# A change to a kernel

A Trainium2 kernel in Tile for eight cores. Each change is traced through the code before it is run; then its result is given, and at the end why.

## The inputs

From the reference program:

~~~python
D_MODEL = 1024
BATCH = 1
SEQ = 256
DEPTH = 1
CHUNK = 64
SB_BLOCK = 128
SB_HEADS = 8
SB_HEAD_DIM = 64
SB_WIDTH = SB_HEADS * SB_HEAD_DIM
RET_HEADS = 8
RET_QK_DIM = 64
RET_V_DIM = 128
RET_QK_WIDTH = RET_HEADS * RET_QK_DIM
RET_V_WIDTH = RET_HEADS * RET_V_DIM
IN_COLS = 3 * SB_WIDTH + 2 * RET_QK_WIDTH + 2 * RET_V_WIDTH
N_BRANCHES = 2
ROPE_BASE = 10000.0
N_GROUPS = 4
EXPERTS_PER_GROUP = 4
N_EXPERTS = N_GROUPS * EXPERTS_PER_GROUP
TOP_K_IN_GROUP = 2
D_FF_EXPERT = 512
EPS = 1e-6
kernel_name = "hybrid_stickbreak_retention_hmoe"
_drawn_inputs = setup_float32
def setup_float32(seed: int = 0) -> dict:
    key = jax.random.key(0)
    ks = jax.random.split(key, 20)
    f32 = jnp.float32
    def w(k, shape, fan_in):
        return jax.random.normal(k, shape, f32) * (fan_in ** -0.5)
    def gain(k, shape):
        return 1.0 + 0.02 * jax.random.normal(k, shape, f32)
    L = DEPTH
    return {
        "x": jax.random.normal(ks[0], (BATCH, SEQ, D_MODEL), f32),
        "norm_mix_g": gain(ks[1], (L, D_MODEL)),
        "w_in": w(ks[2], (L, D_MODEL, IN_COLS), D_MODEL),
        "w_gate": w(ks[3], (L, D_MODEL, N_BRANCHES * D_MODEL), D_MODEL),
        "b_gate": 0.02 * jax.random.normal(ks[4], (L, N_BRANCHES * D_MODEL), f32),
        "w_sb_out": w(ks[5], (L, SB_WIDTH, D_MODEL), SB_WIDTH),
        "w_ret_out": w(ks[6], (L, RET_V_WIDTH, D_MODEL), RET_V_WIDTH),
        "ret_norm_g": gain(ks[7], (L, RET_V_WIDTH)),
        "w_out": w(ks[8], (L, D_MODEL, D_MODEL), D_MODEL),
        "norm_ffn_g": gain(ks[9], (L, D_MODEL)),
        "w_group_router": w(ks[10], (L, D_MODEL, N_GROUPS), D_MODEL),
        "b_group_router": 0.01 * jax.random.normal(ks[11], (L, N_GROUPS), f32),
        "w_expert_router": w(ks[12], (L, D_MODEL, N_EXPERTS), D_MODEL),
        "b_expert_router": 0.01 * jax.random.normal(ks[13], (L, N_EXPERTS), f32),
        "w_exp_gate": w(ks[14], (L, N_EXPERTS, D_MODEL, D_FF_EXPERT), D_MODEL),
        "w_exp_up": w(ks[15], (L, N_EXPERTS, D_MODEL, D_FF_EXPERT), D_MODEL),
        "w_exp_down": w(ks[16], (L, N_EXPERTS, D_FF_EXPERT, D_MODEL), D_FF_EXPERT),
        "norm_final_g": gain(ks[17], (D_MODEL,)),
    }
def setup_float32(seed=0):
    import zlib
    import numpy as np
    out = dict(_drawn_inputs(seed))
    spreads = {}
    factors = {'b_gate': 4.699,
     'ret_norm_g': 22.508,
     'b_group_router': 32.787,
     'b_expert_router': 28.134,
     'norm_final_g': 8.255,
     'norm_ffn_g': 7.38}
    for name, (base, spread) in spreads.items():
        noise = np.random.default_rng([zlib.crc32(name.encode()), seed]).standard_normal(out[name].shape)
        drawn = base * np.exp(spread * noise) if base else spread * noise
        out[name] = __import__('jax').numpy.asarray(drawn.astype(out[name].dtype))
    for name, factor in factors.items():
        out[name] = (out[name] * factor).astype(out[name].dtype)
    return out
def setup_inputs():
    return {k: jnp.asarray(v).astype(jnp.bfloat16) for k, v in setup_float32(0).items()}
~~~

## The kernel

This version passes the check below. Lines that stand in the diff are not repeated here, as marked.

~~~python
# ... lines 1 to 4 stand in the diff
from concourse import mybir
F32 = mybir.dt.float32
F32R = mybir.dt.float32r
BF16 = mybir.dt.bfloat16
ALU = mybir.AluOpType
ACTF = mybir.ActivationFunctionType
AX = mybir.AxisListType
# ... lines 12 to 71 stand in the diff
    for c in range(8):
# ... lines 73 to 133 stand in the diff
        nc.gpsimd.dma_start(gfin[:], ins["norm_final_g"].rearrange("(p j) -> p j", j=8))
        wrb = sb.tile([128, 8, 20], BF16, name="wrb")
        nc.gpsimd.dma_start(wrb[:, :, 0:4], ins["w_group_router"][0].rearrange("(p j) c -> p j c", j=8))
        nc.gpsimd.dma_start(wrb[:, :, 4:20], ins["w_expert_router"][0].rearrange("(p j) c -> p j c", j=8))
        rbb = sb.tile([32, 20], BF16, name="rbb")
# ... lines 139 to 145 stand in the diff
        for q in range(4):
# ... lines 147 to 282 stand in the diff
        nc.scalar.activation(za[:], zp[:], ACTF.Abs)
        nc.scalar.activation(za[:], za[:], ACTF.Exp, scale=-1.0)
# ... lines 285 to 296 stand in the diff
        yssend = sb.tile([128, 128], BF16, name="yssend")
        nc.vector.tensor_copy(yssend[0:64, :], ysp[0:64, :])
        nc.scalar.copy(yssend[64:128, :], ysp2[64:128, :])
        ysall = sb.tile([128, 8, 128], BF16, name="ysall")
        with tc.collective(replica_groups=GROUPS, shared_outs=[ysall[:]], sems=1) as cc:
# ... lines 302 to 362 stand in the diff
        for c in range(8):
            nc.tensor.matmul(ssp[:], onesm[:], hsq[:, c, :], start=c == 0, stop=c == 7)
        hrst = sb.tile([128, 32], F32, name="hrst")
# ... lines 366 to 376 stand in the diff
        lgp = bank(6, [32, 20], name="lgp")
        for c in range(8):
            nc.tensor.matmul(lgp[:], hn[:, c, :], wrf[:, c, :], start=c == 0, stop=c == 7)
        lo = sb.tile([32, 20], F32, name="lo")
        nc.vector.tensor_tensor(out=lo[:], in0=lgp[:], in1=rbb[:], op=ALU.add)
        gm = sb.tile([32, 1], F32, name="gm")
        nc.vector.tensor_reduce(out=gm[:], in_=lo[:, 0:4], axis=AX.X, op=ALU.max)
        ngm = sb.tile([32, 1], F32, name="ngm")
        nc.vector.tensor_scalar(out=ngm[:], in0=gm[:], scalar1=-1.0, scalar2=None, op0=ALU.mult)
        ge = sb.tile([32, 4], F32, name="ge")
        gs = sb.tile([32, 1], F32, name="gs")
        nc.scalar.activation(ge[:], lo[:, 0:4], ACTF.Exp, bias=ngm[:], accum_out=gs[:])
        goff = sb.tile([32, 4], F32, name="goff")
        nc.vector.tensor_scalar(out=goff[:], in0=lo[:, 0:4], scalar1=gm[:], scalar2=-1e30, op0=ALU.is_lt, op1=ALU.mult)
        msk = sb.tile([32, 4, 4], F32, name="msk")
        nc.vector.tensor_tensor(out=msk[:], in0=lo[:, 4:20].rearrange("p (g e) -> p g e", g=4), in1=goff[:].unsqueeze(2).to_broadcast([32, 4, 4]), op=ALU.add)
        mskf = msk[:].rearrange("p g e -> p (g e)")
        top = sb.tile([32, 8], F32, name="top")
        nc.vector.max(top[:], mskf)
        nv1 = sb.tile([32, 1], F32, name="nv1")
        nc.vector.tensor_scalar(out=nv1[:], in0=top[:, 0:1], scalar1=-1.0, scalar2=None, op0=ALU.mult)
        ee = sb.tile([32, 16], F32, name="ee")
        nc.scalar.activation(ee[:], mskf, ACTF.Exp, bias=nv1[:])
        cmb = sb.tile([32, 16], F32, name="cmb")
        s2 = sb.tile([32, 1], F32, name="s2")
        nc.vector.scalar_tensor_tensor(out=cmb[:], in0=mskf, scalar=top[:, 1:2], in1=ee[:], op0=ALU.is_ge, op1=ALU.mult, accum_out=s2[:])
        den = sb.tile([32, 1], F32, name="den")
        nc.vector.tensor_tensor(out=den[:], in0=s2[:], in1=gs[:], op=ALU.mult)
# ... lines 405 to 413 stand in the diff
            cc.wait_inc(recv, inc, acquire=[hall[:]])
        cb = sb.tile([128, 8, 256], BF16, name="cb")
        cT = hall[0:16, :, 256:288]
        yT = [bank(b, [128, 2, 8, 32], name=f"yT{b}") for b in range(4)]
        for pr in range(8):
            cbp = bank(6 + pr % 2, [128, 256], name="cbp")
            nc.tensor.matmul(cbp[:], sel[:, pr, :], cT, start=True, stop=True)
            nc.scalar.copy(cb[:, pr, :], cbp[:])
        hid = []
        for pr in range(9):
            if pr < 8:
                gu = bank(4 + pr % 2, [128, 2, 256], name="gu")
                for u, wt_ in enumerate((wg, wu)):
                    for c in range(8):
                        nc.tensor.matmul(gu[:, u, :], wt_[:, pr, c, :], hall[:, :, c * 32:(c + 1) * 32], start=c == 0, stop=c == 7)
                sl = sb.tile([128, 256], F32, name="sl", tag="sl", bufs=2)
                nc.scalar.activation(sl[:], gu[:, 0, :], ACTF.Silu)
                pu = sb.tile([128, 256], F32, name="pu", tag="pu", bufs=2)
                nc.vector.tensor_tensor(out=pu[:], in0=gu[:, 1, :], in1=sl[:], op=ALU.mult)
                hd = sb.tile([128, 256], BF16, name="hd", tag="hd", bufs=3)
                nc.vector.tensor_tensor(out=hd[:], in0=pu[:], in1=cb[:, pr, :], op=ALU.mult)
                hid.append(hd)
            if pr > 0:
                q = pr - 1
                wdv = wd[:, q, :].rearrange("p (k j) -> p j k", j=8)
                for c in range(8):
                    nc.tensor.matmul(yT[c // 2][:, c % 2].rearrange("p s t -> p (s t)"), wdv[:, c, :], hid[q][:], start=(q == 0 and c % 2 == 0), stop=q == 7, skip_group_check=True)
        ysend = sb.tile([128, 8, 8, 32], BF16, name="ysend")
        for b in range(4):
            dst = ysend[:, :, 2 * b:2 * b + 2, :].rearrange("p s c t -> p c s t")
            if b % 2:
# ... lines 445 to 450 stand in the diff
            inc = cc.remote_dma_broadcast_einops(yred[:], ysend[:].rearrange("p s c t -> p s (c t)"), remote_sem=recv, reduce="R p S f -> S p f", op=ALU.add)
            cc.wait_inc(recv, inc, acquire=[yred[:]], acquire_for_writing=[ysend[:]])
        o = sb.tile([128, 8, 32], F32, name="o")
        of_ = o[:].rearrange("p c t -> p (c t)")
        nc.vector.tensor_tensor(out=of_, in0=hf_, in1=yred[:], op=ALU.add)
        osq = sb.tile([128, 8, 32], F32R, name="osq")
        nc.scalar.activation(osq[:], o[:], ACTF.Square)
        osp = bank(4, [128, 32], name="osp")
        for c in range(8):
            nc.tensor.matmul(osp[:], onesm[:], osq[:, c, :], start=c == 0, stop=c == 7)
        orst = sb.tile([128, 32], F32, name="orst")
        nc.scalar.activation(orst[:], osp[:], ACTF.Ln, scale=1.0, bias=epst[:])
        nc.scalar.activation(orst[:], orst[:], ACTF.Exp, scale=-0.5)
        og = sb.tile([128, 8, 32], F32, name="og")
        nc.vector.tensor_tensor(out=og[:], in0=o[:], in1=gfin[:].unsqueeze(2).to_broadcast([128, 8, 32]), op=ALU.mult)
        ob = sb.tile([128, 8, 32], BF16, name="ob")
        nc.vector.tensor_tensor(out=ob[:], in0=og[:], in1=orst[:].unsqueeze(1).to_broadcast([128, 8, 32]), op=ALU.mult)
        otp = bank(5, [32, 8, 128], BF16, name="otp")
        for c in range(8):
            nc.tensor.transpose(otp[:, c, :], ob[:, c, :], identb)
        fo_ = sb.tile([32, 1024], BF16, name="fo_")
        nc.vector.tensor_copy(fo_[:].rearrange("t (k j) -> t j k", j=8), otp[:])
        fall = sb.tile([32, 8, 1024], BF16, name="fall", tag="big")
        with tc.collective(replica_groups=GROUPS, shared_outs=[fall[:]], sems=1) as cc:
            (recv,) = cc.sems
            inc = cc.remote_dma_broadcast_einops(fall[:], fo_[:], remote_sem=recv, repeat="R p f -> S p R f")
            cc.wait_inc(recv, inc, acquire=[fall[:]])
        nc.sync.dma_start(outs[0][0].rearrange("(r t) n -> t r n", t=32), fall[:])
~~~

## The check

Each version is built for the chip and then run in the instruction-level simulator with its race detector on. The run must end, and the outputs must be finite and agree with the reference within bounds. A version can fail by a data race, a semaphore race, a deadlock, NaN or inf, wrong values, a read of memory that it has not written, or a refusal by the build. The simulator fills memory that was never written with NaN and refuses most reads of bytes that still belong to an earlier tile. Tile gives a tile its slot at its first write; tiles of one tag take their slots in the order in which the code first writes them, while other ready work may be reordered; a deadlock over slots is found when the kernel is built.

## Change 1, to the kernel above

~~~diff
--- before.py
+++ after.py
@@ -1,4 +1,3 @@
-import math
 import ml_dtypes
 import numpy as np
 import concourse.bass as bass
@@ -12,60 +11,46 @@
 GROUPS = [list(range(8))]
 EPS = 1e-6
 ALL8 = ("core_a", "core_b", "hbm")
+LNEXP = "natural_log_exp_and_others"
 def input_shard_spec():
     return {
         "w_sb_out": (None, None, ALL8),
         "w_ret_out": (None, None, ALL8),
-        "w_out": (None, ALL8, None),
         "w_exp_gate": (None, "hbm", None, ("core_a", "core_b")),
         "w_exp_up": (None, "hbm", None, ("core_a", "core_b")),
         "w_exp_down": (None, "hbm", ("core_a", "core_b"), None),
     }
+def _pack(f, dt):
+    fo, cols, off = {}, [], 0
+    for k, v in f.items():
+        fo[k] = (off, off + v.shape[1])
+        off += v.shape[1]
+        cols.append(v)
+    return np.ascontiguousarray(np.concatenate(cols, 1).astype(dt)), fo
 def _tables():
-    f = {}
     half = 32
     inv = 10000.0 ** (-np.arange(half, dtype=np.float32) / half)
     ang = np.arange(256, dtype=np.float32)[None, :] * inv[:, None].astype(np.float32)
     cos, sin = np.cos(ang), np.sin(ang)
     c64 = np.concatenate([cos, cos], 0)
     s64 = np.concatenate([sin, sin], 0)
-    f["cos"] = np.concatenate([c64, c64 * 0.125], 0)
-    f["sin"] = np.concatenate([s64, s64 * 0.125], 0)
+    f = {"cos": np.concatenate([c64, c64 * 0.125], 0), "sin": np.concatenate([s64, s64 * 0.125], 0)}
+    ftab, fo = _pack(f, np.float32)
     s = np.arange(256)[:, None]
     t = np.arange(256)[None, :]
-    dist = np.where(s // 64 <= t // 64, np.abs(t - s), 1e9).astype(np.float32)
-    f["dist"] = np.concatenate([dist[:128, :], dist[128:, 128:]], 1)
-    rot = np.zeros((128, 128), np.float32)
-    swap = np.zeros((128, 128), np.float32)
-    for b in (0, 64):
-        for d in range(32):
-            rot[b + 32 + d, b + d] = -1.0
-            rot[b + d, b + 32 + d] = 1.0
+    dist = np.where(s // 64 <= t // 64, np.abs(t - s), 1e9)
+    swap = np.zeros((128, 128))
     for d in range(128):
         swap[d, (d + 64) % 128] = 1.0
-    f["rot"], f["swap"] = rot, swap
-    f["ident"] = np.eye(128, dtype=np.float32)
-    f["ones"] = np.ones((128, 128), np.float32)
-    f["qs"] = np.where(np.arange(128)[:, None] < 64, 0.125, 1.0).astype(np.float32)
-    fo, cols, off = {}, [], 0
-    for k, v in f.items():
-        fo[k] = (off, off + v.shape[1])
-        off += v.shape[1]
-        cols.append(v)
-    ftab = np.ascontiguousarray(np.concatenate(cols, 1).astype(np.float32))
-    b = {}
     i = np.arange(128)
-    b["ident"] = np.eye(128)
-    b["nmask"] = np.where(i[:, None] < i[None, :], 0.0, -1e30)
-    b["ntri"] = np.where(i[:, None] >= i[None, :], -1.0, 0.0)
-    b["nones"] = -np.ones((128, 128))
-    b["swap"] = swap
-    bo, cols, off = {}, [], 0
-    for k, v in b.items():
-        bo[k] = (off, off + v.shape[1])
-        off += v.shape[1]
-        cols.append(v)
-    btab = np.ascontiguousarray(np.concatenate(cols, 1).astype(ml_dtypes.bfloat16))
+    b = {
+        "nmask": np.where(i[:, None] < i[None, :], 0.0, -1e30),
+        "ntri": np.where(i[:, None] >= i[None, :], -1.0, 0.0),
+        "swap": swap,
+        "dist": np.concatenate([dist[:128, :], dist[128:, 128:]], 1),
+    }
+    btab, bo = _pack(b, ml_dtypes.bfloat16)
+    ident = np.ascontiguousarray(np.eye(128).astype(ml_dtypes.bfloat16))
     lg = np.log(1.0 - 2.0 ** (-5.0 - np.arange(8, dtype=np.float64))).astype(np.float32)
     lgt = np.ascontiguousarray(np.repeat(lg[:, None], 128, 1))
     sel = np.zeros((8, 16, 8, 128), np.float32)
@@ -73,61 +58,61 @@
         for i in range(8):
             sel[c, (c % 2) * 8 + i, i, :] = 1.0
     sel = np.ascontiguousarray(sel.reshape(128, 1024).astype(ml_dtypes.bfloat16))
-    return ftab, fo, btab, bo, lgt, sel
+    return ftab, fo, btab, bo, ident, lgt, sel
 def kernel(tc, ins, outs):
     nc = tc.nc
     PSUM = bass.MemoryType.PSUM
-    ftab, fo, btab, bo, lgt, selt = _tables()
+    ftab, fo, btab, bo, idt, lgt, selt = _tables()
     fdram = nc.inline_tensor(ftab, "ftab")
     bdram = nc.inline_tensor(btab, "btab")
+    idram = nc.inline_tensor(idt, "idt")
     sdram = nc.inline_tensor(selt, "seltab")
     ldram = nc.inline_tensor(lgt, "lgt")
     with tc.tile_pool(name="sb", bufs=1) as sb, tc.tile_pool(name="ps", bufs=1, space=PSUM) as ps:
-        pid = nc.partition_id()
         def bank(i, shape, dt=F32, name=None):
             return ps.tile(shape, dt, tag=f"b{i}", name=name)
-        x = sb.tile([128, 2, 1024], BF16, name="x")
+        x = sb.tile([128, 2, 1024], BF16, name="x", tag="xh")
         for t in range(2):
             nc.sync.dma_start(x[:, t, :], ins["x"][0, t * 128:(t + 1) * 128, :])
+        identt = sb.tile([128, 128], BF16, name="identt")
+        nc.scalar.dma_start(identt[:], idram[:, :])
+        identb = identt[:]
+        nc.scalar.preload_act_table_set(LNEXP)
+        gmix = sb.tile([128, 8], BF16, name="gmix")
+        nc.gpsimd.dma_start(gmix[:], ins["norm_mix_g"][0].rearrange("(p j) -> p j", j=8))
+        spid = nc.sync.partition_id()
         w = sb.tile([128, 8, 832], BF16, name="w")
         win = ins["w_in"][0].rearrange("(p j) c -> p j c", j=8)
         wga = ins["w_gate"][0].rearrange("(p j) c -> p j c", j=8)
+        for i in range(2):
+            nc.sync.dma_start(w[:, :, 64 * i:64 + 64 * i], win[:, :, bass.ds(spid * 64 + 1536 + 512 * i, 64)])
+        for i in range(3):
+            nc.sync.dma_start(w[:, :, 128 + 64 * i:192 + 64 * i], win[:, :, bass.ds(spid * 64 + 512 * i, 64)])
+        for i in range(2):
+            nc.sync.dma_start(w[:, :, 320 + 128 * i:448 + 128 * i], win[:, :, bass.ds(spid * 128 + 2560 + 1024 * i, 128)])
+        ft = sb.tile([128, ftab.shape[1]], F32, name="ft")
+        nc.scalar.dma_start(ft[:], fdram[:, :])
         bt = sb.tile([128, btab.shape[1]], BF16, name="bt")
-        ft = sb.tile([128, ftab.shape[1]], F32, name="ft")
         nc.gpsimd.dma_start(bt[:], bdram[:, :])
-        gmix = sb.tile([128, 8], BF16, name="gmix")
-        nc.gpsimd.dma_start(gmix[:], ins["norm_mix_g"][0].rearrange("(p j) -> p j", j=8))
-        for hf in range(2):
-            js = slice(hf * 4, hf * 4 + 4)
-            for sec in range(5):
-                dst = [0, 64, 128, 448, 512][sec]
-                (nc.sync if sec % 2 else nc.scalar).dma_start(
-                    w[:, js, dst:dst + 64], win[:, js, bass.ds(pid * 64 + sec * 512, 64)])
-            for sec in range(2):
-                (nc.sync if sec % 2 else nc.scalar).dma_start(
-                    w[:, js, 192 + sec * 128:320 + sec * 128], win[:, js, bass.ds(pid * 128 + 2560 + sec * 1024, 128)])
-        nc.gpsimd.dma_start(ft[:], fdram[:, :])
+        gpid = nc.gpsimd.partition_id()
         lg = sb.tile([128, 1], F32, name="lg")
-        nc.gpsimd.dma_start(lg[:], ldram[bass.ds(pid, 1), :].rearrange("a p -> p a"))
-        for hf in range(2):
-            js = slice(hf * 4, hf * 4 + 4)
-            for sec in range(2):
-                (nc.sync if sec % 2 else nc.scalar).dma_start(
-                    w[:, js, 576 + sec * 128:704 + sec * 128], wga[:, js, bass.ds(pid * 128 + sec * 1024, 128)])
+        nc.gpsimd.dma_start(lg[:], ldram[bass.ds(gpid, 1), :].rearrange("a p -> p a"))
         xo = sb.tile([32, 1024], BF16, name="xo")
-        nc.gpsimd.dma_start(xo[:], ins["x"][0, bass.ds(pid * 32, 32), :])
+        nc.gpsimd.dma_start(xo[:], ins["x"][0, bass.ds(gpid * 32, 32), :])
+        gro = sb.tile([128, 1], BF16, name="gro")
+        nc.gpsimd.dma_start(gro[:], ins["ret_norm_g"][0, bass.ds(gpid * 128, 128)].rearrange("(p a) -> p a", a=1))
         bg = sb.tile([128, 2], BF16, name="bg")
         for sec in range(2):
-            nc.gpsimd.dma_start(bg[:, sec:sec + 1], ins["b_gate"][0, bass.ds(pid * 128 + sec * 1024, 128)].rearrange("(p a) -> p a", a=1))
+            nc.gpsimd.dma_start(bg[:, sec:sec + 1], ins["b_gate"][0, bass.ds(gpid * 128 + sec * 1024, 128)].rearrange("(p a) -> p a", a=1))
+        for i in range(2):
+            nc.sync.dma_start(w[:, :, 576 + 128 * i:704 + 128 * i], wga[:, :, bass.ds(spid * 128 + 1024 * i, 128)])
+        wrt = sb.tile([128, 8, 128], BF16, name="wrt")
+        nc.sync.dma_start(wrt[:], ins["w_ret_out"][0].rearrange("(h d) c -> d h c", d=128))
         wsb = sb.tile([128, 8, 128], BF16, name="wsb")
         for q in range(2):
-            nc.gpsimd.dma_start(wsb[q * 64:q * 64 + 64], ins["w_sb_out"][0].rearrange("(h d) c -> d h c", d=64))
-        wrt = sb.tile([128, 8, 128], BF16, name="wrt")
-        nc.sync.dma_start(wrt[:], ins["w_ret_out"][0].rearrange("(h d) c -> d h c", d=128))
-        wo = sb.tile([128, 1024], BF16, name="wo")
-        nc.sync.dma_start(wo[:], ins["w_out"][0])
-        gret8 = sb.tile([8, 128], BF16, name="gret8")
-        nc.gpsimd.dma_start(gret8[:], ins["ret_norm_g"][0].rearrange("(h d) -> h d", d=128))
+            nc.sync.dma_start(wsb[q * 64:q * 64 + 64], ins["w_sb_out"][0].rearrange("(h d) c -> d h c", d=64))
+        wof = sb.tile([128, 8, 1024], BF16, name="wof")
+        nc.sync.dma_start(wof[:], ins["w_out"][0].rearrange("(r p) c -> p r c", p=128))
         gffn = sb.tile([128, 8], BF16, name="gffn")
         nc.gpsimd.dma_start(gffn[:], ins["norm_ffn_g"][0].rearrange("(p j) -> p j", j=8))
         gfin = sb.tile([128, 8], BF16, name="gfin")
@@ -139,7 +124,7 @@
         nc.gpsimd.dma_start(rbb[:, 0:4], ins["b_group_router"][0:1, :].partition_broadcast(32))
         nc.gpsimd.dma_start(rbb[:, 4:20], ins["b_expert_router"][0:1, :].partition_broadcast(32))
         sel = sb.tile([16, 8, 128], BF16, name="sel")
-        nc.gpsimd.dma_start(sel[:].rearrange("p r k -> p (r k)"), sdram[bass.ds(pid * 16, 16), :])
+        nc.gpsimd.dma_start(sel[:].rearrange("p r k -> p (r k)"), sdram[bass.ds(gpid * 16, 16), :])
         wg = sb.tile([128, 8, 8, 128], BF16, name="wg")
         wu = sb.tile([128, 8, 8, 128], BF16, name="wu")
         wd = sb.tile([128, 8, 1024], BF16, name="wd")
@@ -147,136 +132,110 @@
             es = slice(q * 2, q * 2 + 2)
             nc.sync.dma_start(wg[:, es], ins["w_exp_gate"][0, es].rearrange("e (p j) f -> p e j f", j=8))
             nc.sync.dma_start(wu[:, es], ins["w_exp_up"][0, es].rearrange("e (p j) f -> p e j f", j=8))
-        for q in range(2):
-            nc.sync.dma_start(wd[:, q * 4:q * 4 + 4], ins["w_exp_down"][0, q * 4:q * 4 + 4].rearrange("e f n -> f e n"))
+            nc.sync.dma_start(wd[:, es], ins["w_exp_down"][0, es].rearrange("e f n -> f e n"))
         fr = lambda k: ft[:, fo[k][0]:fo[k][1]]
         br = lambda k: bt[:, bo[k][0]:bo[k][1]]
-        identb = br("ident")
-        sqs = sb.tile([128, 1024], F32, name="sqs")
+        ones = sb.tile([128, 128], F32, name="ones")
+        nc.gpsimd.memset(ones[:], 1.0)
+        onesr = sb.tile([128, 128], F32R, name="onesr")
+        nc.gpsimd.tensor_copy(onesr[:], ones[:])
+        onesm = sb.tile([128, 128], F32R, name="onesm")
+        nc.gpsimd.tensor_scalar(out=onesm[:], in0=ones[:], scalar1=1.0 / 1024, scalar2=None, op0=ALU.mult)
+        onesv = sb.tile([128, 128], F32R, name="onesv")
+        nc.gpsimd.tensor_scalar(out=onesv[:], in0=ones[:], scalar1=1.0 / 128, scalar2=None, op0=ALU.mult)
+        nones = sb.tile([128, 128], BF16, name="nones")
+        nc.gpsimd.memset(nones[:], -1.0)
+        swapr = sb.tile([128, 128], F32R, name="swapr")
+        nc.gpsimd.tensor_copy(swapr[:], br("swap"))
+        idf = sb.tile([32, 32], F32, name="idf")
+        nc.gpsimd.tensor_copy(idf[:], identt[0:32, 0:32])
+        epst = sb.tile([128, 1], F32, name="epst")
+        nc.gpsimd.memset(epst[:], EPS)
+        sqs = sb.tile([128, 1024], BF16, name="sqs")
         ss = sb.tile([128, 2], F32, name="ss")
         for t in range(2):
             nc.scalar.activation(sqs[:], x[:, t, :], ACTF.Square, accum_out=ss[:, t:t + 1])
         rstd = sb.tile([128, 2], F32, name="rstd")
-        epst = sb.tile([128, 1], F32, name="epst")
-        nc.vector.memset(epst[:], EPS)
         nc.scalar.activation(rstd[:], ss[:], ACTF.Ln, scale=1.0 / 1024, bias=epst[:])
+        rstd2 = sb.tile([128, 2], F32, name="rstd2")
+        nc.scalar.activation(rstd2[:], rstd[:], ACTF.Exp, scale=-1.0)
         nc.scalar.activation(rstd[:], rstd[:], ACTF.Exp, scale=-0.5)
+        gmixf = sb.tile([128, 8], F32, name="gmixf")
+        nc.vector.tensor_copy(gmixf[:], gmix[:])
         xT = sb.tile([128, 8, 256], F32R, name="xT")
         xv = x[:].rearrange("p t (k j) -> p t j k", j=8)
-        for hj in range(2):
-            xp = bank(hj, [128, 4, 256], BF16, name="xp")
-            for j in range(4):
+        for q in range(4):
+            xp = bank(q, [128, 2, 256], BF16, name="xp")
+            for j in range(2):
                 for t in range(2):
-                    nc.tensor.transpose(xp[:, j, t * 128:(t + 1) * 128], xv[:, t, hj * 4 + j, :], identb)
-            if hj:
-                nc.scalar.copy(xT[:, 4:8, :], xp[:])
+                    nc.tensor.transpose(xp[:, j, t * 128:(t + 1) * 128], xv[:, t, q * 2 + j, :], identb)
+            if q < 3:
+                nc.vector.tensor_tensor(out=xT[:, 2 * q:2 * q + 2, :], in0=xp[:], in1=gmixf[:, 2 * q:2 * q + 2].unsqueeze(2).to_broadcast([128, 2, 256]), op=ALU.mult)
             else:
-                nc.vector.tensor_copy(xT[:, 0:4, :], xp[:])
-        onesr = sb.tile([128, 128], F32R, name="onesr")
-        nc.gpsimd.tensor_copy(onesr[:], fr("ones"))
-        rotr = sb.tile([128, 128], F32R, name="rotr")
-        nc.gpsimd.tensor_copy(rotr[:], fr("rot"))
-        swapr = sb.tile([128, 128], F32R, name="swapr")
-        nc.gpsimd.tensor_copy(swapr[:], fr("swap"))
-        onesm = sb.tile([128, 128], F32R, name="onesm")
-        nc.gpsimd.tensor_scalar(out=onesm[:], in0=fr("ones"), scalar1=1.0 / 1024, scalar2=None, op0=ALU.mult)
+                for j in range(2):
+                    nc.scalar.activation(xT[:, 6 + j, :], xp[:, j, :], ACTF.Copy, scale=gmixf[:, 6 + j:7 + j])
         diag = sb.tile([128, 2, 128], F32R, name="diag")
+        wr = sb.tile([128, 8, 960], F32R, name="wr", tag="big")
+        nc.vector.tensor_copy(wr[:, :, 0:128], w[:, :, 0:128])
+        wsrc = w[:, :, 0:128].rearrange("p j (s h d) -> p j s h d", s=2, h=2)
+        wdst = wr[:, :, 832:960].rearrange("p j (s h d) -> p j s h d", s=2, h=2)
+        for s in range(2):
+            nc.scalar.activation(wdst[:, :, s, 0, :], wsrc[:, :, s, 1, :], ACTF.Copy, scale=-1.0)
+            nc.vector.tensor_copy(wdst[:, :, s, 1, :], wsrc[:, :, s, 0, :])
+        nc.scalar.activation(wr[:, :, 128:192], w[:, :, 128:192], ACTF.Copy, scale=0.125)
+        nc.vector.tensor_copy(wr[:, :, 192:256], w[:, :, 192:256])
+        nc.vector.tensor_copy(wr[:, :, 256:320], w[:, :, 256:320])
         for t in range(2):
-            nc.vector.tensor_scalar(out=diag[:, t, :], in0=fr("ident"), scalar1=rstd[:, t:t + 1], scalar2=None, op0=ALU.mult)
-        rbp = bank(2, [128, 256], name="rbp")
+            nc.vector.tensor_scalar(out=diag[:, t, :], in0=identb, scalar1=rstd[:, t:t + 1], scalar2=None, op0=ALU.mult)
+        nc.vector.tensor_copy(wr[:, :, 320:448], w[:, :, 320:448])
+        nc.scalar.copy(wr[:, :, 448:576], w[:, :, 448:576])
+        def feat(out, lo, n):
+            for j in range(8):
+                nc.tensor.matmul(out, wr[:, j, lo:lo + n], xT[:, j, :], start=j == 0, stop=j == 7)
+        qkp = bank(4, [128, 2, 256], name="qkp")
+        feat(qkp[:, 0, :], 0, 128)
+        feat(qkp[:, 1, :], 832, 128)
+        rbp = bank(5, [128, 256], name="rbp")
         nc.tensor.matmul(rbp[:], onesr[:], diag[:].rearrange("p t n -> p (t n)"), start=True, stop=True)
         rb = sb.tile([128, 256], F32, name="rb")
-        nc.vector.tensor_copy(rb[:], rbp[:])
-        gmixf = sb.tile([128, 8], F32, name="gmixf")
-        nc.vector.tensor_copy(gmixf[:], gmix[:])
-        wr = sb.tile([128, 8, 832], F32R, name="wr", tag="big")
-        for lo, hi in ((0, 576), (576, 832)):
-            for j in range(8):
-                if j % 2 or lo:
-                    nc.scalar.activation(wr[:, j, lo:hi], w[:, j, lo:hi], ACTF.Copy, scale=gmixf[:, j:j + 1])
-                else:
-                    nc.vector.tensor_scalar(out=wr[:, j, lo:hi], in0=w[:, j, lo:hi], scalar1=gmixf[:, j:j + 1], scalar2=None, op0=ALU.mult)
-        qkp = bank(2, [128, 256], name="qkp")
-        skp = bank(3, [128, 256], name="skp")
-        tkp = [bank(4 + t, [128, 320], name=f"tkp{t}") for t in range(2)]
-        gp = [bank(6 + s, [128, 256], name=f"gp{s}") for s in range(2)]
-        for j in range(8):
-            st, sp = j == 0, j == 7
-            nc.tensor.matmul(qkp[:], wr[:, j, 448:576], xT[:, j, :], start=st, stop=sp)
-            nc.tensor.matmul(skp[:], wr[:, j, 0:128], xT[:, j, :], start=st, stop=sp)
-            for t in range(2):
-                nc.tensor.matmul(tkp[t][:], xT[:, j, t * 128:(t + 1) * 128], wr[:, j, 128:448], start=st, stop=sp)
-        for j in range(8):
-            for s in range(2):
-                nc.tensor.matmul(gp[s][:], wr[:, j, 576 + s * 128:704 + s * 128], xT[:, j, :], start=j == 0, stop=j == 7)
-        qk = sb.tile([128, 256], F32R, name="qk")
-        nc.vector.tensor_tensor(out=qk[:], in0=qkp[:], in1=rb[:], op=ALU.mult)
-        sk = sb.tile([128, 256], BF16, name="sk")
-        nc.vector.scalar_tensor_tensor(out=sk[:], in0=skp[:], scalar=fr("qs"), in1=rb[:], op0=ALU.mult, op1=ALU.mult)
-        vr = sb.tile([128, 2, 128], F32R, name="vr")
-        vs = sb.tile([128, 2, 64], BF16, name="vs")
-        nrstd = sb.tile([128, 2], F32, name="nrstd")
-        nc.vector.tensor_scalar(out=nrstd[:], in0=rstd[:], scalar1=-1.0, scalar2=None, op0=ALU.mult)
-        sil = sb.tile([128, 2, 128], F32, name="sil")
-        eg = sb.tile([128, 2, 128], F32, name="eg")
-        for t in range(2):
-            nc.scalar.activation(vr[:, t, :], tkp[t][:, 64:192], ACTF.Copy, scale=rstd[:, t:t + 1])
-            nc.scalar.activation(vs[:, t, :], tkp[t][:, 0:64], ACTF.Copy, scale=rstd[:, t:t + 1])
-            nc.scalar.activation(eg[:, t, :], tkp[t][:, 192:320], ACTF.Exp, scale=nrstd[:, t:t + 1])
-        rotp = bank(0, [128, 256], name="rotp")
-        nc.tensor.matmul(rotp[:], rotr[:], qk[:], start=True, stop=True)
+        nc.scalar.copy(rb[:], rbp[:])
+        dec = sb.tile([128, 384], F32, name="dec")
+        nc.scalar.activation(dec[:], br("dist"), ACTF.Exp, scale=lg[:])
         t1 = sb.tile([128, 256], F32, name="t1")
-        nc.vector.tensor_tensor(out=t1[:], in0=qk[:].bitcast(F32), in1=fr("cos"), op=ALU.mult)
+        nc.vector.tensor_tensor(out=t1[:], in0=qkp[:, 0, :], in1=fr("cos"), op=ALU.mult)
         t2 = sb.tile([128, 256], F32, name="t2")
-        nc.vector.tensor_tensor(out=t2[:], in0=rotp[:], in1=fr("sin"), op=ALU.mult)
+        nc.vector.tensor_tensor(out=t2[:], in0=qkp[:, 1, :], in1=fr("sin"), op=ALU.mult)
         qkr = sb.tile([128, 256], F32R, name="qkr")
         nc.vector.tensor_tensor(out=qkr[:], in0=t1[:], in1=t2[:], op=ALU.add)
-        swp = bank(1, [128, 256], name="swp")
+        decr = sb.tile([128, 384], F32, name="decr")
+        nc.gpsimd.tensor_tensor(out=decr[:, 0:256], in0=dec[:, 0:256], in1=rb[:], op=ALU.mult)
+        nc.gpsimd.tensor_tensor(out=decr[:, 256:384], in0=dec[:, 256:384], in1=rb[:, 128:256], op=ALU.mult)
+        skp = bank(6, [64, 2, 256], name="skp")
+        feat(skp[:, 0, :], 128, 64)
+        feat(skp[:, 1, :], 192, 64)
+        sk = sb.tile([64, 2, 256], BF16, name="sk")
+        nc.vector.tensor_tensor(out=sk[:], in0=skp[:], in1=rb[0:64, :].unsqueeze(1).to_broadcast([64, 2, 256]), op=ALU.mult)
+        swp = bank(0, [128, 256], name="swp")
         nc.tensor.matmul(swp[:], swapr[:], qkr[:], start=True, stop=True)
         krs = sb.tile([64, 256], F32R, name="krs")
         nc.scalar.copy(krs[:], swp[0:64, :])
-        scp = bank(2, [128, 384], name="scp")
+        tkp = bank(7, [128, 2, 256], name="tkp")
+        for t in range(2):
+            for j in range(8):
+                nc.tensor.matmul(tkp[:, t, :], xT[:, j, t * 128:(t + 1) * 128], wr[:, j, 256:512], start=j == 0, stop=j == 7)
+        vr = sb.tile([128, 2, 128], F32R, name="vr")
+        vs = sb.tile([128, 2, 64], BF16, name="vs")
+        scp = bank(1, [128, 384], name="scp")
         nc.tensor.matmul(scp[:, 0:256], krs[:, 0:128], qkr[0:64, :], start=True, stop=True)
         nc.tensor.matmul(scp[:, 256:384], krs[:, 128:256], qkr[0:64, 128:256], start=True, stop=True)
-        dec = sb.tile([128, 384], F32, name="dec")
-        nc.scalar.activation(dec[:], fr("dist"), ACTF.Exp, scale=lg[:])
         sT = sb.tile([128, 384], F32R, name="sT")
-        nc.vector.tensor_tensor(out=sT[:], in0=scp[:], in1=dec[:], op=ALU.mult)
-        yp = bank(0, [128, 2, 128], name="yp")
-        nc.tensor.matmul(yp[:, 0, :], sT[:, 0:128], vr[:, 0, :], start=True, stop=True)
-        nc.tensor.matmul(yp[:, 1, :], sT[:, 128:256], vr[:, 0, :], start=True, stop=False)
-        nc.tensor.matmul(yp[:, 1, :], sT[:, 256:384], vr[:, 1, :], start=False, stop=True)
-        ysq = sb.tile([128, 128], F32, name="ysq")
-        yss = sb.tile([128, 2], F32, name="yss")
+        nc.vector.tensor_tensor(out=sT[:], in0=scp[:], in1=decr[:], op=ALU.mult)
         for t in range(2):
-            nc.scalar.activation(ysq[:], yp[:, t, :], ACTF.Square, accum_out=yss[:, t:t + 1])
-        yrs = sb.tile([128, 2], F32, name="yrs")
-        nc.scalar.activation(yrs[:], yss[:], ACTF.Ln, scale=1.0 / 128, bias=epst[:])
-        nc.scalar.activation(yrs[:], yrs[:], ACTF.Exp, scale=-0.5)
-        nc.vector.tensor_scalar(out=eg[:], in0=eg[:], scalar1=1.0, scalar2=None, op0=ALU.add)
-        nc.vector.reciprocal(eg[:], eg[:])
-        for t in range(2):
-            nc.vector.scalar_tensor_tensor(out=sil[:, t, :], in0=tkp[t][:, 192:320], scalar=rstd[:, t:t + 1], in1=eg[:, t, :], op0=ALU.mult, op1=ALU.mult)
-        ya = sb.tile([128, 2, 128], F32, name="ya")
-        for t in range(2):
-            nc.vector.scalar_tensor_tensor(out=ya[:, t, :], in0=yp[:, t, :], scalar=yrs[:, t:t + 1], in1=sil[:, t, :], op0=ALU.mult, op1=ALU.mult)
-        yTp = bank(1, [128, 256], name="yTp")
-        for t in range(2):
-            nc.tensor.transpose(yTp[:, t * 128:(t + 1) * 128], ya[:, t, :], fr("ident"))
-        yrsend = sb.tile([128, 256], F32R, name="yrsend")
-        nc.vector.tensor_copy(yrsend[:], yTp[:])
-        yrall = sb.tile([128, 8, 256], F32R, name="yrall")
-        with tc.collective(replica_groups=GROUPS, shared_outs=[yrall[:]], sems=1) as cc:
-            (recv,) = cc.sems
-            inc = cc.remote_dma_broadcast_einops(yrall[:], yrsend[:], remote_sem=recv, repeat="R p f -> S p R f")
-            cc.wait_inc(recv, inc, acquire=[yrall[:]])
-        kwp = bank(3, [128, 256], name="kwp")
-        nc.tensor.matmul(kwp[:], br("swap"), sk[:], start=True, stop=True)
-        kT = sb.tile([64, 256], BF16, name="kT")
-        nc.scalar.copy(kT[:], kwp[0:64, :])
-        zp = bank(4, [128, 384], name="zp")
-        nc.tensor.matmul(zp[:, 0:256], kT[:, 0:128], sk[0:64, :], start=True, stop=False, skip_group_check=True)
-        nc.tensor.matmul(zp[:, 256:384], kT[:, 128:256], sk[0:64, 128:256], start=False, stop=False, skip_group_check=True)
+            nc.scalar.activation(vr[:, t, :], tkp[:, t, 64:192], ACTF.Copy, scale=rstd2[:, t:t + 1])
+            nc.vector.tensor_scalar(out=vs[:, t, :], in0=tkp[:, t, 0:64], scalar1=rstd[:, t:t + 1], scalar2=None, op0=ALU.mult)
+        zp = bank(2, [128, 384], name="zp")
+        nc.tensor.matmul(zp[:, 0:256], sk[:, 1, 0:128], sk[:, 0, :], start=True, stop=False, skip_group_check=True)
+        nc.tensor.matmul(zp[:, 256:384], sk[:, 1, 128:256], sk[:, 0, 128:256], start=False, stop=False, skip_group_check=True)
         nc.tensor.matmul(zp[:, 0:128], identb, br("nmask"), start=False, stop=False, skip_group_check=True)
         nc.tensor.matmul(zp[:, 256:384], identb, br("nmask"), start=False, stop=True, skip_group_check=True)
         za = sb.tile([128, 384], F32, name="za")
@@ -285,12 +244,44 @@
         nc.scalar.activation(za[:], za[:], ACTF.Ln, bias=1.0)
         spt = sb.tile([128, 384], BF16, name="spt")
         nc.vector.scalar_tensor_tensor(out=spt[:], in0=zp[:], scalar=0.0, in1=za[:], op0=ALU.max, op1=ALU.add)
+        rgp = bank(3, [128, 256], name="rgp")
+        feat(rgp[:], 448, 128)
+        rgs = sb.tile([128, 256], F32, name="rgs")
+        nc.vector.tensor_tensor(out=rgs[:], in0=rgp[:], in1=rb[:], op=ALU.mult)
+        rgc = sb.tile([128, 256], F32, name="rgc")
+        nc.vector.tensor_scalar(out=rgc[:], in0=rgs[:], scalar1=-80.0, scalar2=None, op0=ALU.max)
+        nc.scalar.activation(rgc[:], rgc[:], ACTF.Exp, scale=-1.0)
+        nc.scalar.activation(rgc[:], rgc[:], ACTF.Ln, bias=1.0)
+        nc.scalar.activation(rgc[:], rgc[:], ACTF.Exp, scale=-1.0)
+        grof = sb.tile([128, 1], F32, name="grof")
+        nc.gpsimd.tensor_copy(grof[:], gro[:])
+        sil = sb.tile([128, 256], F32, name="sil")
+        nc.vector.scalar_tensor_tensor(out=sil[:], in0=rgs[:], scalar=grof[:], in1=rgc[:], op0=ALU.mult, op1=ALU.mult)
+        yp = bank(5, [128, 256], name="yp")
+        nc.tensor.matmul(yp[:], vr[:, 0, :], sT[:, 0:256], start=True, stop=False, skip_group_check=True)
+        nc.tensor.matmul(yp[:, 128:256], vr[:, 1, :], sT[:, 256:384], start=False, stop=True, skip_group_check=True)
+        ysq = sb.tile([128, 256], F32R, name="ysq")
+        nc.scalar.activation(ysq[:], yp[:], ACTF.Square)
+        msp = bank(0, [128, 256], name="msp")
+        nc.tensor.matmul(msp[:], onesv[:], ysq[:], start=True, stop=True)
+        ysc = sb.tile([128, 256], F32, name="ysc")
+        nc.scalar.activation(ysc[:], msp[:], ACTF.Ln, bias=epst[:])
+        nc.scalar.activation(ysc[:], ysc[:], ACTF.Exp, scale=-0.5)
+        yu = sb.tile([128, 256], F32, name="yu")
+        nc.vector.tensor_tensor(out=yu[:], in0=yp[:], in1=sil[:], op=ALU.mult)
+        yrsend = sb.tile([128, 256], F32R, name="yrsend")
+        nc.vector.tensor_tensor(out=yrsend[:], in0=yu[:], in1=ysc[:], op=ALU.mult)
+        yrall = sb.tile([128, 8, 256], F32R, name="yrall")
+        with tc.collective(replica_groups=GROUPS, shared_outs=[yrall[:]], sems=1) as cc:
+            (recv,) = cc.sems
+            inc = cc.remote_dma_broadcast_einops(yrall[:], yrsend[:], remote_sem=recv, repeat="R p f -> S p R f")
+            cc.wait_inc(recv, inc, acquire=[yrall[:]])
         nc.tensor.matmul(zp[:, :], br("ntri"), spt[:], start=False, stop=False, skip_group_check=True)
-        nc.tensor.matmul(zp[:, 128:256], br("nones"), spt[:, 256:384], start=False, stop=True, skip_group_check=True)
+        nc.tensor.matmul(zp[:, 128:256], nones[:], spt[:, 256:384], start=False, stop=True, skip_group_check=True)
         wt = sb.tile([128, 384], BF16, name="wt")
         nc.scalar.activation(wt[:], zp[:], ACTF.Exp)
-        ysp = bank(5, [128, 128], name="ysp")
-        ysp2 = bank(3, [128, 128], name="ysp2")
+        ysp = bank(1, [128, 128], name="ysp")
+        ysp2 = bank(4, [128, 128], name="ysp2")
         nc.tensor.matmul(ysp[0:64, :], vs[:, 0, :], wt[:, 0:128], start=True, stop=True)
         nc.tensor.matmul(ysp2[64:128, :], vs[:, 0, :], wt[:, 128:256], start=True, stop=False)
         nc.tensor.matmul(ysp2[64:128, :], vs[:, 1, :], wt[:, 256:384], start=False, stop=True)
@@ -302,61 +293,62 @@
             (recv,) = cc.sems
             inc = cc.remote_dma_broadcast_einops(ysall[:], yssend[:], remote_sem=recv, repeat="R p f -> S p R f")
             cc.wait_inc(recv, inc, acquire=[ysall[:]])
-        bgn = sb.tile([128, 2], F32, name="bgn")
-        nc.vector.tensor_scalar(out=bgn[:], in0=bg[:], scalar1=-1.0, scalar2=None, op0=ALU.mult)
+        nc.vector.tensor_copy(wr[:, :, 576:704], w[:, :, 576:704])
+        nc.scalar.copy(wr[:, :, 704:832], w[:, :, 704:832])
+        gp = bank(6, [128, 2, 256], name="gp")
+        for s in range(2):
+            feat(gp[:, s, :], 576 + s * 128, 128)
         gt = sb.tile([128, 2, 256], F32, name="gt")
+        nc.vector.tensor_tensor(out=gt[:], in0=gp[:], in1=rb[:].unsqueeze(1).to_broadcast([128, 2, 256]), op=ALU.mult)
+        bgf = sb.tile([128, 2], F32, name="bgf")
+        nc.gpsimd.tensor_copy(bgf[:], bg[:])
         for s in range(2):
-            nc.vector.tensor_tensor(out=gt[:, s, :], in0=gp[s][:], in1=rb[:], op=ALU.mult)
-            nc.scalar.activation(gt[:, s, :], gt[:, s, :], ACTF.Exp, scale=-1.0, bias=bgn[:, s:s + 1])
-        nc.vector.tensor_scalar(out=gt[:], in0=gt[:], scalar1=1.0, scalar2=None, op0=ALU.add)
-        nc.vector.reciprocal(gt[:], gt[:])
-        gretp = bank(6, [128, 8], BF16, name="gretp")
-        nc.tensor.transpose(gretp[:], gret8[:], identb[0:8, 0:8])
-        gret = sb.tile([128, 8], F32, name="gret")
-        nc.vector.tensor_copy(gret[:], gretp[:])
+            nc.vector.tensor_scalar(out=gt[:, s, :], in0=gt[:, s, :], scalar1=bgf[:, s:s + 1], scalar2=-80.0, op0=ALU.add, op1=ALU.max)
+        nc.scalar.activation(gt[:], gt[:], ACTF.Exp, scale=-1.0)
+        nc.scalar.activation(gt[:], gt[:], ACTF.Ln, bias=1.0)
+        nc.scalar.activation(gt[:], gt[:], ACTF.Exp, scale=-1.0)
         wrtr = sb.tile([128, 8, 128], F32R, name="wrtr")
-        nc.vector.tensor_tensor(out=wrtr[:], in0=wrt[:], in1=gret[:].unsqueeze(2).to_broadcast([128, 8, 128]), op=ALU.mult)
-        wor = sb.tile([128, 8, 128], F32R, name="wor")
-        nc.vector.tensor_copy(wor[:], wo[:].rearrange("p (k j) -> p j k", j=8))
-        rtp = bank(7, [128, 256], name="rtp")
-        for r in range(8):
-            nc.tensor.matmul(rtp[:], wrtr[:, r, :], yrall[:, r, :], start=r == 0, stop=r == 7)
-        sbp = [bank(b, [128, 128], name=f"sbp{b}") for b in (4, 5)]
-        for q in range(2):
-            for r in range(8):
-                nc.tensor.matmul(sbp[q][:], wsb[q * 64:q * 64 + 64, r, :], ysall[q * 64:q * 64 + 64, r, :], start=r == 0, stop=r == 7)
-        m1 = sb.tile([128, 256], F32, name="m1")
-        m2 = sb.tile([128, 256], F32, name="m2")
-        mix = sb.tile([128, 256], F32R, name="mix")
-        nc.vector.tensor_tensor(out=m2[:], in0=rtp[:], in1=gt[:, 1, :], op=ALU.mult)
-        for q in range(2):
-            qs = slice(q * 128, q * 128 + 128)
-            nc.vector.tensor_tensor(out=m1[:, qs], in0=sbp[q][:], in1=gt[:, 0, qs], op=ALU.mult)
-        nc.vector.tensor_tensor(out=mix[:], in0=m1[:], in1=m2[:], op=ALU.add)
-        hsend = sb.tile([128, 8, 8, 32], F32, name="hsend")
-        for b in range(4):
-            hp = bank(b, [128, 2, 8, 32], name=f"hp{b}")
-            for i in range(2):
-                nc.tensor.matmul(hp[:, i].rearrange("p s t -> p (s t)"), wor[:, 2 * b + i, :], mix[:], start=True, stop=True)
-            dst = hsend[:, :, 2 * b:2 * b + 2, :].rearrange("p s c t -> p c s t")
-            if b % 2:
-                nc.scalar.copy(dst, hp[:])
-            else:
-                nc.vector.tensor_copy(dst, hp[:])
-        hrs = sb.tile([128, 256], F32, name="hrs")
-        with tc.collective(replica_groups=GROUPS, shared_outs=[hrs[:]], shared_ins=[hsend[:]], sems=1) as cc:
-            (recv,) = cc.sems
-            inc = cc.remote_dma_broadcast_einops(hrs[:], hsend[:].rearrange("p s c t -> p s (c t)"), remote_sem=recv, reduce="R p S f -> S p f", op=ALU.add)
-            cc.wait_inc(recv, inc, acquire=[hrs[:]], acquire_for_writing=[hsend[:]])
-        xop = bank(4, [128, 8, 32], BF16, name="xop")
+        nc.vector.tensor_copy(wrtr[:], wrt[:])
+        xop = bank(7, [128, 8, 32], BF16, name="xop")
         xov = xo[:].rearrange("t (k j) -> t j k", j=8)
         for j in range(8):
             nc.tensor.transpose(xop[:, j, :], xov[:, j, :], identb[0:32, 0:32])
-        h = sb.tile([128, 8, 32], F32, name="h")
         xoT = sb.tile([128, 8, 32], F32, name="xoT")
         nc.scalar.copy(xoT[:], xop[:])
+        wrf = sb.tile([128, 8, 20], F32, name="wrf")
+        nc.gpsimd.tensor_copy(wrf[:], wrb[:])
+        gffnf = sb.tile([128, 8], F32, name="gffnf")
+        nc.gpsimd.tensor_copy(gffnf[:], gffn[:])
+        rtp = bank(3, [128, 256], name="rtp")
+        for r in range(8):
+            nc.tensor.matmul(rtp[:], wrtr[:, r, :], yrall[:, r, :], start=r == 0, stop=r == 7)
+        sbp = bank(2, [128, 2, 128], name="sbp")
+        for q in range(2):
+            for r in range(8):
+                nc.tensor.matmul(sbp[:, q, :], wsb[q * 64:q * 64 + 64, r, :], ysall[q * 64:q * 64 + 64, r, :], start=r == 0, stop=r == 7)
+        m1 = sb.tile([128, 256], F32, name="m1")
+        m2 = sb.tile([128, 256], F32, name="m2")
+        mix = sb.tile([128, 256], F32, name="mix")
+        nc.vector.tensor_tensor(out=m2[:], in0=rtp[:], in1=gt[:, 1, :], op=ALU.mult)
+        nc.vector.tensor_tensor(out=m1[:], in0=sbp[:].rearrange("p q t -> p (q t)"), in1=gt[:, 0, :], op=ALU.mult)
+        nc.vector.tensor_tensor(out=mix[:], in0=m1[:], in1=m2[:], op=ALU.add)
+        mixv = mix[:].rearrange("p (s t) -> p s t", t=32)
+        msend = sb.tile([128, 8, 2, 32], BF16, name="msend")
+        nc.vector.tensor_copy(msend[:, :, 0, :], mixv)
+        nc.vector.tensor_tensor(out=msend[:, :, 1, :], in0=mixv, in1=msend[:, :, 0, :], op=ALU.subtract)
+        mall = sb.tile([128, 8, 64], BF16, name="mall")
+        with tc.collective(replica_groups=GROUPS, shared_outs=[mall[:]], shared_ins=[msend[:]], sems=1) as cc:
+            (recv,) = cc.sems
+            inc = cc.remote_dma_broadcast_einops(mall[:], msend[:].rearrange("p s v t -> p s (v t)"), remote_sem=recv, rearrange="R P S F -> S P R F")
+            cc.wait_inc(recv, inc, acquire=[mall[:]], acquire_for_writing=[msend[:]])
+        hp = bank(4, [128, 8, 2, 32], name="hp")
+        for c in range(8):
+            for r in range(8):
+                nc.tensor.matmul(hp[:, c].rearrange("p v t -> p (v t)"), wof[:, r, :].rearrange("p (k j) -> p j k", j=8)[:, c, :], mall[:, r, :], start=r == 0, stop=r == 7)
+        h = sb.tile([128, 8, 32], F32, name="h")
         hf_ = h[:].rearrange("p c t -> p (c t)")
-        nc.vector.tensor_tensor(out=hf_, in0=hrs[:], in1=xoT[:].rearrange("p c t -> p (c t)"), op=ALU.add)
+        nc.vector.tensor_tensor(out=h[:], in0=hp[:, :, 0, :], in1=xoT[:], op=ALU.add)
+        nc.vector.tensor_tensor(out=h[:], in0=h[:], in1=hp[:, :, 1, :], op=ALU.add)
         hsq = sb.tile([128, 8, 32], F32R, name="hsq")
         nc.scalar.activation(hsq[:], h[:], ACTF.Square)
         ssp = bank(5, [128, 32], name="ssp")
@@ -366,11 +358,9 @@
         nc.scalar.activation(hrst[:], ssp[:], ACTF.Ln, scale=1.0, bias=epst[:])
         nc.scalar.activation(hrst[:], hrst[:], ACTF.Exp, scale=-0.5)
         hg = sb.tile([128, 8, 32], F32, name="hg")
-        nc.vector.tensor_tensor(out=hg[:], in0=h[:], in1=gffn[:].unsqueeze(2).to_broadcast([128, 8, 32]), op=ALU.mult)
+        nc.vector.tensor_tensor(out=hg[:], in0=h[:], in1=gffnf[:].unsqueeze(2).to_broadcast([128, 8, 32]), op=ALU.mult)
         hn = sb.tile([128, 8, 32], F32, name="hn")
         nc.vector.tensor_tensor(out=hn[:], in0=hg[:], in1=hrst[:].unsqueeze(1).to_broadcast([128, 8, 32]), op=ALU.mult)
-        wrf = sb.tile([128, 8, 20], F32, name="wrf")
-        nc.gpsimd.tensor_copy(wrf[:], wrb[:])
         hsnd = sb.tile([128, 9, 32], BF16, name="hsnd")
         nc.gpsimd.memset(hsnd[:, 8, :], 0.0)
         nc.scalar.copy(hsnd[:, 0:8, :], hn[:])
@@ -405,9 +395,10 @@
         nc.vector.reciprocal(den[:], den[:])
         nc.vector.tensor_scalar(out=cmb[:], in0=cmb[:], scalar1=den[:], scalar2=None, op0=ALU.mult)
         cTp = bank(7, [16, 32], name="cTp")
-        nc.tensor.transpose(cTp[:], cmb[:], fr("ident")[0:32, 0:32])
+        nc.tensor.transpose(cTp[:], cmb[:], idf[:])
         nc.vector.tensor_copy(hsnd[0:16, 8, :], cTp[:])
-        hall = sb.tile([128, 8, 288], BF16, name="hall")
+        nc.scalar.preload_act_table_set("silu_and_others")
+        hall = sb.tile([128, 8, 288], BF16, name="hall", tag="xh")
         with tc.collective(replica_groups=GROUPS, shared_outs=[hall[:]], sems=1) as cc:
             (recv,) = cc.sems
             inc = cc.remote_dma_broadcast_einops(hall[:], hsnd[:].rearrange("p c t -> p (c t)"), remote_sem=recv, repeat="R p f -> S p R f")
@@ -445,6 +436,7 @@
                 nc.scalar.copy(dst, yT[b][:])
             else:
                 nc.vector.tensor_copy(dst, yT[b][:])
+        nc.scalar.preload_act_table_set(LNEXP)
         yred = sb.tile([128, 256], BF16, name="yred")
         with tc.collective(replica_groups=GROUPS, shared_outs=[yred[:]], shared_ins=[ysend[:]], sems=1) as cc:
             (recv,) = cc.sems
~~~

### Trace

1. Hunks in order.
- Header: `LNEXP`; the `w_out` shard entry goes.
- Tables: `ft` keeps cos and sin; `bt` holds nmask, ntri, swap, dist; a new identity table is added.
- Loads: `x` takes tag `xh`; `w` gets a new column order; `spid` and `gpid` appear; new `gro` and `wof` [128,8,1024].
- Front: GpSimd builds ones, `onesv`, `nones`, `swapr`, `idf`; the norm gain moves into `xT`; `wr` grows to 960 columns under `big`; banks 0-7 are reassigned.
- Retention: `decr`, `rstd2`, a transposed `yp`, `msp`.
- Gates: sigmoid through Ln and Exp.
- Mixer: the reduce of `hsend` becomes an exchange of `msend` into `mall`, then `hp`.
- Tail: `idf`, table preloads, `hall` in `xh`.

2. Columns of `w`. Input sections start at 0, 512, 1024 (stick-breaking q, k, v), 1536, 2048 (retention q, k), 2560 (v), 3584 (gate). The loads put retention q,k at 0:128, stick q,k,v at 128:320, retention v,g at 320:576, branch gates at 576:832. `tkp` multiplies `wr[:, j, 256:512]`: its columns 0:64 are stick v, 64:192 retention v, and the last 64 are part of g, unused. All of 256:576 is converted before that matmul. The consumers read `tkp[:, t, 0:64]` and `64:192`, which agree.

3. Is the rotation still right without `rotr`? The old matrix gave out[d] = -in[d+32] and out[d+32] = in[d] in each 64. Now `wdst[..., s, 0]` is -1 times `wsrc[..., s, 1]` and `wdst[..., s, 1]` is `wsrc[..., s, 0]`. The columns 832:960 feed `qkp[:, 1]`. Same sign, same place; the 0.125 still sits in the k half of cos and sin.

4. Where did the row scales go? `qkr` now lacks rstd on both sides. `decr` multiplies by `rb` at the query token; 256:384 takes `rb[:, 128:256]`, matching its token range. The key factor must appear elsewhere: `vr` is scaled by `rstd2`, Exp(-1·Ln) = rstd squared, one for v and one for k. `rstd2` reads the Ln value before `rstd` is overwritten in place; that is an ordinary write-after-read that Tile orders. Stick q and k each get `rb` in `sk`; q has its 0.125 in `wr`. The input gain reaches every projection through `xT`, indexed j and partition k, as `xv` transposes it.

5. Does bf16 `dist` lose accuracy? Live entries are integers up to 255, exact with eight significant bits; 1e9 rounds but still drives Exp to 0.

6. Transposed retention. `yp` [d, t] gets `vr[:,0]` against `sT[:, 0:256]` with start, then 128:256 gets `vr[:,1]` against 256:384. The PSUM rule in the Trainium skill is that a matmul without the first flag adds where the written bit is set; the first matmul set it on all 256 columns. The norm sums over d, now partitions: `onesv` (1/128) times `ysq` gives the mean on every partition. `gro` is the head's 128 gains on partitions, so removing the gain from `wrtr` balances.

7. Accumulation groups sharing a bank: `qkp`, `skp`, `tkp`, `gp`, `sbp`, `hp`. In `hp`, c=0 runs r=0..7 and ends before c=1 starts; likewise c=4 and c=7. The first flag of a later group clears bits, not data, and no closed group accumulates again. `zp` writes 0:256 with start, then 256:384 without: its bits were just cleared, so it overwrites. No open group is cut.

8. PSUM sizes and reuse. `hp` is 8·2·32·4 = 2048 bytes, one bank; `tkp`, `gp`, `skp`, `qkp` are 2048 too. Chains: bank 0 xp, swp, msp; 1 xp, scp, ysp; 2 xp, zp, sbp; 3 xp, rgp, rtp; 4 qkp, ysp2, hp; 5 rbp, yp, ssp; 6 skp, gp, lgp; 7 tkp, xop, cTp. Each tile's last reader stands before the successor's first write and needs nothing from it. For example `wt` reads `zp` before `sbp`, and `yu` reads `yp` before `ssp`. No slot cycle results.

9. SBUF sum, bytes per partition, rounded to 32. Inputs including `xh` 4608, `w` 13312, `wof` 16384 and expert weights 49152: 96064. Constants 2976: 99040. `sqs`, statistics and gain 2176: 101216. `xT`, `diag` 9216: 110432. `big` 8·960·4 = 30720: 141152. `rb` to `decr` 7168: 148320. `sk`, `krs`, `vr`, `vs`, `sT` 4864: 153184. `za` to `sil` 5408: 158592. `ysq` to `yrall` 12288: 170880. `wt`, `yssend`, `ysall` 3072: 173952. Gates, `wrtr`, `xoT`, router weights 7872: 181824. Mix and exchange 5120: 186944. `h` to `hsnd` 4800: 191744. Router 576: 192320. `cb` 4096, sl/pu/hd 5632, `ysend` 4096, `yred` 512: 206656. Output tiles 3712 and `fo_` 2048: 212416. The Trainium skill's SBUF page gives about 208 KiB usable. It fits by about 400 bytes, thin; the sharing of `xh` supplies the last 4096. Any hidden builder allotment is not visible.

10. May `hall` land on `x` while a slow core still reads `x`? Both readers of `x`, the squares and the `xp` transposes, precede three collectives in data flow before that of `hall`. `shared_outs=[hall[:]]` declares the remote target, so the slot's release belongs to its readiness. A peer also cannot finish `hn` without this core's `msend`, which depends on `xT`. That dependence orders the reads independently. `fall` on `wr` is ordered likewise, through `gp`, `gt` and `mix`.

11. Exchange. `msend` [p, s, v, t] carries high and low bf16 halves, 64 values per destination. `rearrange="R P S F -> S P R F"` gives each core `mall[p, r, 64]`: rank r's 128 mixed columns for its own 32 tokens. `wof` row r·128+p matches, and `[:, c, :]` selects columns k·8+c, so `hp[k, c]` aligns with `xoT`. The wait acquires `mall`, and `msend` for writing. `w_out` is full-size once its shard entry is gone. The builder's handling of the `rearrange` keyword is not visible.

12. Operands. GpSimd touches only SBUF: `swapr`, `decr`, `idf`, `gffnf`. `h` takes one PSUM input per instruction. `cmb` and `idf` are both fp32. `spid` appears only in sync DMAs and `gpid` only in GpSimd ones. `identt` is loaded before the transposes, `epst` before Ln.

13. Can the new sigmoid overflow? The clamp at -80 bounds Exp near 5.5e34, finite; the drawn gates are of order one anyway. Masked scores of -1e30 give Exp 0, Ln(1) = 0. `LNEXP` is a set that the Trainium skill's ScalarE page lists as holding both exp and ln; a load is placed before an activation needing another set, so the preloads do not decide values.

14. Weighing: no fault follows from the lines. The riskiest new access is the remote write of `hall` over `x`, closed by the `msend`/`mall` exchange that depends on `xT`; the margin of about 400 bytes and the unseen keywords are what remain. A pass is expected.

Verdict before the run: it passes the check (chance of passing: 77 in 100).

### Result

The version failed with a data race.

~~~text
concourse.bass_interp.WorkerRaceCondition: Worker process crashed during simulation: 1 (exit code 1), 2 (exit code 1), 3 (exit code 1), 4 (exit code 1), 5 (exit code 1), 6 (exit code 1), 7 (exit code 1), 8 (exit code 1)
Worker 1 raised bass_rust.PsumBankConflict: PSUM bank conflict (core 0): PE WRITE(sbp_441) and the earlier PE WRITE(sbp_441) both use PSUM bank 2, partitions 0-31, and nothing orders them: the earlier instruction is PE instruction #169 and engine PE is only synchronized with PE instructions through #145. PSUM collision: two Tensor Engine matmuls from different row tiles (stationary operands at SBUF partitions 0 and 64, tiling mode 64x128) write the same PSUM bank quadrant (partitions 0-127 and 0-127) without ordering. The PE array runs different row tiles of one tiling mode concurrently; on tr [cut]
Prior Instruction I-449 :  PE Matmult out=[dt.float32@sbp_441_set:[[256, 128], [1, 128]]] in=[dt.bfloat16@ysall_382_set+896:[[1024, 64], [1, 128]], dt.bfloat16@wsb_137_set+896:[[1024, 64], [1, 128]]] start_tensor_calc=False stop_tensor_calc=True tile_size=(64, 128) tile_position=(0, 0) ldweights=False  layer=timed_kernel
Current Instruction I-450 :  PE Matmult out=[dt.float32@sbp_441_set+128:[[256, 128], [1, 128]]] in=[dt.bfloat16@ysall_382_set+65536:[[1024, 64], [1, 128]], dt.bfloat16@wsb_137_set+65536:[[1024, 64], [1, 128]]] start_tensor_calc=True stop_tensor_calc=False tile_size=(64, 128) tile_position=(64, 0) ldweights=False  layer=timed_kernel
Prior Instruction Traceback:
File "kernel.py", line 328, in kernel
nc.tensor.matmul(sbp[:, q, :], wsb[q * 64:q * 64 + 64, r, :], ysall[q * 64:q * 64 + 64, r, :], start=r == 0, stop=r == 7)
~~~

## Trying a fix

The message names two writes of `sbp` in PSUM bank 2. I-449 is q=0, r=7 (offset 896 = 7·128), with 64 contraction rows from partition 0, tile position (0, 0). I-450 is q=1, r=0, rows from partition 64, position (64, 0), output offset 128. They are different row tiles of mode 64x128. The PE may run both at once, and disjoint columns do not separate them inside a bank. PE is synchronized only through #145, while the earlier write is #169; the rest of the sentence is cut. The change set this off by replacing two `sbp` banks with `bank(2, [128, 2, 128], name="sbp")`. A repair can give each row tile its own bank. Bank 1 serves: `ysp` is read into `yssend`, before `ysall` exists. No other printed bank mixes row tiles 0 and 64.

~~~diff
--- before.py
+++ after.py
@@ -323,13 +323,15 @@
         for r in range(8):
             nc.tensor.matmul(rtp[:], wrtr[:, r, :], yrall[:, r, :], start=r == 0, stop=r == 7)
-        sbp = bank(2, [128, 2, 128], name="sbp")
+        sbp = [bank(b, [128, 128], name=f"sbp{b}") for b in (2, 1)]
         for q in range(2):
             for r in range(8):
-                nc.tensor.matmul(sbp[:, q, :], wsb[q * 64:q * 64 + 64, r, :], ysall[q * 64:q * 64 + 64, r, :], start=r == 0, stop=r == 7)
+                nc.tensor.matmul(sbp[q][:], wsb[q * 64:q * 64 + 64, r, :], ysall[q * 64:q * 64 + 64, r, :], start=r == 0, stop=r == 7)
         m1 = sb.tile([128, 256], F32, name="m1")
         m2 = sb.tile([128, 256], F32, name="m2")
         mix = sb.tile([128, 256], F32, name="mix")
         nc.vector.tensor_tensor(out=m2[:], in0=rtp[:], in1=gt[:, 1, :], op=ALU.mult)
-        nc.vector.tensor_tensor(out=m1[:], in0=sbp[:].rearrange("p q t -> p (q t)"), in1=gt[:, 0, :], op=ALU.mult)
+        for q in range(2):
+            qs = slice(q * 128, q * 128 + 128)
+            nc.vector.tensor_tensor(out=m1[:, qs], in0=sbp[q][:], in1=gt[:, 0, qs], op=ALU.mult)
         nc.vector.tensor_tensor(out=mix[:], in0=m1[:], in1=m2[:], op=ALU.add)
         mixv = mix[:].rearrange("p (s t) -> p s t", t=32)
~~~

Row tile 0 now writes only bank 2 and row tile 64 only bank 1, so neither pair of matmuls meets in a bank. Bank 1 then runs xp, scp, ysp, the second sbp tile, yT1, with each reader before the next writer; SBUF use is unchanged. The first run stopped before the `msend` exchange, `hp` and the reuse of the `xh` slot, so a fault there could still appear. Their traced layout and order look sound. Chance of passing: 85 in 100.

The patched version passed the check.

The passing run confirms that separate banks remove the reported conflict, and the check finds no second fault behind it; the patched version was not run on a chip. The statement above that row tile 0 writes only bank 2 and row tile 64 only bank 1 holds for the `sbp` matmuls alone. The `scp` matmuls, whose operands `krs` and `qkr[0:64]` start at partition 0, write bank 1 from row tile 0. They are ordered before the second `sbp` tile, because `sT` reads `scp` before `ysp` takes the bank, and `yssend` reads `ysp` before that tile does. The patch cures the fault: the two row tiles may still run concurrently, and no wait between them is added. It gives up the single-bank packing of `sbp` and the single read into `m1`, which is now two. The printed lines show no other place to mend.

## Why change 1 failed

The deciding rule is in the Trainium skill's PSUM page: different row tiles may not write one bank quadrant at the same time, and software must keep them apart. Before the change, the removed `for b in (4, 5)` gave each row tile its own bank.

A chip would be exposed too: that page measures error 1004 for such writes at four or more fp32 columns per matmul, and these write 128. This kernel on a chip is not run.

The trace in hindsight. Step 7 went wrong. It lists `sbp` among the "Accumulation groups sharing a bank" and closes on "No open group is cut". That holds for the written bits, but the step took sequential groups on TensorE to be enough and did not ask where the operands start. The slice `q * 64:q * 64 + 64` gives the two starts.

Step 8 has the same gap: it checks `sbp` in bank 2 only against other tiles. The order of tiles that it lists for each bank agrees with the code.

Step 12's operand check covered engines and dtypes, not tile positions, so step 14's "no fault follows from the lines" fails. The thin space margin of step 9 did not refuse the build. The `msend` exchange and the slot of `hall` over `x`, which steps 10, 11 and 14 weighed as the risks, passed in the patched version. The neighbouring `ysp` and `ysp2` take different banks, and their `vs` and `wt` operands all start at partition 0.

To carry over. When a change packs matmul outputs into one PSUM bank, compare the start partitions of their stationary and moving operands: where they put the matmuls in different row tiles of one tiling mode and the outputs share a 32-partition quadrant of the bank, queue order and disjoint columns do not separate the writes. Give each row tile its own bank, or make sure that the later write waits until the earlier one has completed.
